# A change to a kernel

A Trainium2 kernel in raw Bass. Each change is traced through the code before it is run; then its result is given, and at the end why.

## The inputs

From the reference program:

~~~python
D_MODEL = 1024
BATCH = 1
SEQ = 512
DEPTH = 1
D_RNN = 1280
N_RNN_BLOCKS = 10
RNN_BLOCK = D_RNN // N_RNN_BLOCKS
RNN_CONV_WIDTH = 4
LRU_C = 8.0
N_HEADS = 8
HEAD_DIM = 128
D_ATTN = N_HEADS * HEAD_DIM
Q_BLOCK = 128
D_FF = 3 * D_MODEL
FFN_CONV_WIDTH = 3
RMS_EPS = 1e-6
SPLIT_SIZES = (D_RNN, D_RNN, D_ATTN, D_ATTN, D_ATTN, N_HEADS, 2 * D_MODEL)
D_IN = sum(SPLIT_SIZES)
N_MOD = 6
kernel_name = "hybrid_rglru_fox_convffn_adaln"
_drawn_inputs = setup_inputs
def setup_inputs(seed: int = 0) -> dict:
    key = jax.random.key(seed)
    ks = iter(jax.random.split(key, 40))
    nrm = lambda shape, s: jax.random.normal(next(ks), shape, jnp.float32) * s
    L = DEPTH
    a0 = jax.random.uniform(next(ks), (L, D_RNN), jnp.float32, 0.9, 0.999)
    return {
        "x": nrm((BATCH, SEQ, D_MODEL), 1.0),
        "c": nrm((BATCH, D_MODEL), 1.0),
        "w_ada": nrm((L, D_MODEL, N_MOD * D_MODEL), D_MODEL ** -0.5),
        "b_ada": nrm((L, N_MOD * D_MODEL), 0.01),
        "g_norm1": 1.0 + nrm((L, D_MODEL), 0.02),
        "w_in": nrm((L, D_MODEL, D_IN), D_MODEL ** -0.5),
        "w_rnn_conv": nrm((L, RNN_CONV_WIDTH, D_RNN), RNN_CONV_WIDTH ** -0.5),
        "b_rnn_conv": nrm((L, D_RNN), 0.01),
        "w_lru_a": nrm((L, N_RNN_BLOCKS, RNN_BLOCK, RNN_BLOCK), RNN_BLOCK ** -0.5),
        "b_lru_a": nrm((L, D_RNN), 0.01),
        "w_lru_i": nrm((L, N_RNN_BLOCKS, RNN_BLOCK, RNN_BLOCK), RNN_BLOCK ** -0.5),
        "b_lru_i": nrm((L, D_RNN), 0.01),
        "lru_lambda": jnp.log(a0) - jnp.log1p(-a0),
        "b_fgate": 3.0 + nrm((L, N_HEADS), 0.1),
        "w_proj_rnn": nrm((L, D_RNN, D_MODEL), D_RNN ** -0.5),
        "w_proj_attn": nrm((L, D_ATTN, D_MODEL), D_ATTN ** -0.5),
        "w_out": nrm((L, D_MODEL, D_MODEL), D_MODEL ** -0.5),
        "g_norm2": 1.0 + nrm((L, D_MODEL), 0.02),
        "w_ffn_up": nrm((L, D_MODEL, 2 * D_FF), D_MODEL ** -0.5),
        "w_ffn_conv": nrm((L, FFN_CONV_WIDTH, D_FF), FFN_CONV_WIDTH ** -0.5),
        "b_ffn_conv": nrm((L, D_FF), 0.01),
        "w_ffn_down": nrm((L, D_FF, D_MODEL), D_FF ** -0.5),
        "w_ada_final": nrm((D_MODEL, 2 * D_MODEL), D_MODEL ** -0.5),
        "b_ada_final": nrm((2 * D_MODEL,), 0.01),
        "g_final": 1.0 + nrm((D_MODEL,), 0.02),
    }
def setup_inputs(seed=0):
    import zlib
    import numpy as np
    out = dict(_drawn_inputs(seed))
    spreads = {}
    factors = {'b_ada': 3.691,
     'g_norm1': 5.088,
     'b_rnn_conv': 8.0,
     'b_lru_a': 35.389,
     'b_lru_i': 31.582,
     'b_fgate': 64.0,
     'g_norm2': 4.952,
     'b_ffn_conv': 37.322,
     'b_ada_final': 5.46,
     'g_final': 9.714}
    for name, (base, spread) in spreads.items():
        noise = np.random.default_rng([zlib.crc32(name.encode()), seed]).standard_normal(out[name].shape)
        drawn = base * np.exp(spread * noise) if base else spread * noise
        out[name] = __import__('jax').numpy.asarray(drawn.astype(out[name].dtype))
    for name, factor in factors.items():
        out[name] = (out[name] * factor).astype(out[name].dtype)
    return out
~~~

## The kernel

This version passes the check below. Parts that the changes do not touch are left out, as marked.

~~~python
import concourse.bass as bass
from concourse import mybir
from contextlib import ExitStack
FP32 = mybir.dt.float32
F32R = mybir.dt.float32r
BF16 = mybir.dt.bfloat16
ACT = mybir.ActivationFunctionType
ALU = mybir.AluOpType
AX_X = mybir.AxisListType.X
ds = bass.ds
P = 128
T = 512
NB = T // P
D = 1024
KD = D // P
DR = 1280
NR = DR // P
H = 8
# ... lines 19 to 23 left out
RING = 2
ARENA_KB = 206
COL_XR, COL_GR = 0, DR
COL_Q = 2 * DR
COL_K, COL_V = COL_Q + D, COL_Q + 2 * D
# ... lines 29 to 32 left out
C_MIX = C_RNN + NR
C_ATT = C_MIX + 2 * KD
C_PRA = C_ATT + 4 * H // 2
# ... lines 36 to 53 left out
def hybrid_block(nc, x, c, w_ada, b_ada, g_norm1, w_in, w_rnn_conv, b_rnn_conv, w_lru_a, b_lru_a,
# ... lines 55 to 58 left out
    with ctx:
# ... lines 60 to 64 left out
        def at(name, kb, shape, dtype=FP32):
            return nc.alloc_sbuf_tensor_at(name, shape, dtype, offset=base + int(kb * KB))
        HI, LO = 0, 1
        h = at("h", 0, [P, 2, KD, T], F32R)
        wsplit = at("wsplit", 32, [P, RING, 2, 2048], F32R)
        wraw = at("wraw", 64, [P, RING, 2048])
# ... lines 71 to 109 left out
        vh = at("vh", 170, [P, 2, NB, 2 * P], F32R)
# ... lines 111 to 113 left out
        xn = at("xn", 178, [P, 2, D])
        htmp2 = at("htmp2", 186, [P, 2, T])
        g1row = at("g1row", 194, [P, D])
# ... lines 117 to 119 left out
        wraw_x = at("wraw_x", 80, [P, 2, 2048])
        wsplit_x = at("wsplit_x", 0, [P, 2, 2, 2048], F32R)
        act_x = at("act_x", 144, [P, 4, 2, T], F32R)
        bc = at("bc", 178, [P, 3, D])
        g_rows = at("g_rows", 190, [P, D])
# ... lines 125 to 132 stand in the diff
        ones = at("ones", 200.5, [P, P])
        identb = at("identb", 201, [P, P], BF16)
        maskb = at("maskb", 201.25, [P, P], BF16)
# ... lines 136 to 144 stand in the diff
        cact, csig, ccol = cols(0, KD), cols(8, KD), cols(152, KD)
        gs1 = cols(16, KD)
        gs2 = cols(24, KD)
        ss1, rs1 = cols(32, NB), cols(36, NB)
        ms2, rs2 = cols(40, NB), cols(44, NB)
# ... lines 150 to 159 left out
        ps = ctx.enter_context(nc.psum_tensor("ps", [P, 8, T], FP32))
        nF_dram = nc.dram_tensor("nF_dram", [H, T], FP32).ap()
        w_in_v = w_in[0].rearrange("(k p) n -> p k n", p=P)
# ... lines 163 to 175 left out
        small_loaded = sem("small_loaded")
        x_loaded = [sem(f"x_loaded{b}") for b in range(NB)]
        w_loaded = [sem(f"w_loaded{s}") for s in range(RING)]
# ... lines 179 to 185 left out
        g1_loaded = sem("g1_loaded")
        wo_loaded = [sem(f"wo_loaded{n}") for n in range(2)]
        nF_stored = sem("nF_stored")
# ... lines 189 to 193 left out
        w_hi = sem("w_hi")
        w_lo = sem("w_lo")
        w_used = sem("w_used")
        tile0 = sem("tile0")
        newton_step = sem("newton_step")
        consts = sem("consts")
# ... lines 200 to 222 left out
        fw_hi = sem("fw_hi")
        fw_lo = sem("fw_lo")
        fl_mm = sem("fl_mm")
        fl_step = sem("fl_step")
        fl_act = sem("fl_act")
        nFq_mm = sem("nFq_mm")
# ... lines 229 to 247 left out
        mixa_done = sem("mixa_done")
        siga_done = sem("siga_done")
        att_hi = sem("att_hi")
        att_lo = sem("att_lo")
# ... lines 252 to 304 left out
        def landed(c0, i=0, stride=2):
            return 16 * (c0 // 2 + 1) + 8 * stride * i
        def whole(c0, i=0, stride=2):
            return c0 + RING + 1 + stride * i
        def first(c0, i=0, stride=2):
            return c0 + 1 - (2 * KD if c0 >= C_ATT - 4 else 0) - (2 if c0 >= C_UP else 0) + stride * i
# ... lines 311 to 333 left out
        def _(sp):
            def load(c0, i, src, k, n, stride=2):
                s = c0 % 2
                sp.wait_ge(w_lo, c0 + 1 + stride * i)
                sp.dma_start(wraw[:, s, 0:k * n].rearrange("p (k n) -> p k n", k=k), src)\
                  .then_inc(w_loaded[s], 16)
            def load_ada(idx, src, raw=(ada_raw[:, 0], ada_raw[:, 1])):
                for s in range(2):
                    sp.wait_ge(ada_part, 8 * (idx - N_START) + ADA_FIRST + 4 * s - 4)
                    sp.dma_start(raw[s], src[:, 4 * s:4 * s + 4, :]).then_inc(ada_loaded[s], 16)
# ... lines 344 to 346 left out
            def cols_of(v, col, n):
                return v[:, :, ds(col, n)]
            def load_first(n):
                g, v, q = n // 4, n // 2 % 2, n % 2
                if n >= 6:
                    sp.wait_ge(ada_mm, 1)
# ... lines 353 to 355 left out
            def load_half(raw, col, half, loaded):
                sp.dma_start(raw[:, 1024 * half:1024 * half + 1024].rearrange("p (k n) -> p k n", k=4),
                             cols_of(w_in_v, col, 256)[:, 4 * half:4 * half + 4, :]).then_inc(loaded, 16)
            sp.dma_start(ccol, c[0].rearrange("(k p) -> p k", p=P), allow_slow_non_contiguous=True)\
              .then_inc(c_loaded, 16)
            for b in range(NB):
                sp.dma_start(x_nat[:, b], x_v[:, b]).then_inc(x_loaded[b], 16)
            def rows(a, r0, src, n):
                sp.dma_start(vrows[r0:r0 + n, a], src).then_inc(vec_loaded, 16)
# ... lines 365 to 374 left out
            load_half(wraw[:, 1], COL_GR, 0, wh_loaded[1])
            load_half(wraw[:, 0], COL_XR + 256, 0, wh_loaded[0])
            for n in range(4, 8):
                load_first(n)
            load_half(wraw_r0, COL_XR, 1, wr0_loaded[1])
# ... lines 380 to 386 stand in the diff
            sp.wait_ge(ada_mm, 2)
            load_lru(ds(0, 2))
            load(C_RNN + 1, 1, cols_of(w_in_v, COL_GR + 256, 256), KD, 256)
            sp.wait_ge(lru_lo, 2)
            load_lru(ds(2, 2))
            with sp.Fori(2, NR // 2) as i:
                load(C_RNN, i, cols_of(w_in_v, COL_XR + 256 * i, 256), KD, 256)
                load(C_RNN + 1, i, cols_of(w_in_v, COL_GR + 256 * i, 256), KD, 256)
                sp.wait_ge(lru_lo, 1 + i)
                load_lru(ds(2 * i, 2))
            load(C_MIX, 0, cols_of(w_in_v, COL_MR, P), KD, P)
            load(C_MIX + 1, 0, cols_of(w_in_v, COL_MR + P, P), KD, P)
            with sp.Fori(0, KD - 2) as j:
                load(C_MIX + 2, j, cols_of(w_pr_v, P * j, P), NR, P)
                load(C_MIX + 3, j, cols_of(w_in_v, COL_MR + 2 * P + P * j, P), KD, P)
            load(C_MIX + 14, 0, cols_of(w_pr_v, 6 * P, P), NR, P)
            load(C_MIX + 15, 0, cols_of(w_pr_v, 7 * P, P), NR, P)
            load_ada2(4)
            def load_nF(i4):
# ... lines 406 to 422 stand in the diff
                sp.wait_ge(s_add, 2 * i4)
                load_nF(i4)
            for i in range(1, H // 2):
                load_step(4 * i)
                if i < H // 2 - 1:
                    load_ada2(2 * i + 4)
            load(C_PRA - 1, 0, cols_of(w_in_v, COL_MA + 768, 256), KD, 256)
            for cc in range(4):
                load(C_PRA + cc, 0, cols_of(w_pa_v, 256 * cc, 256), KD, 256)
            for half in range(2):
                load(C_OUT + half, 0, w_out_v[:, 0:4, T * half:T * half + T], 4, T)
            sp.wait_ge(pv_mm, H)
            for half in range(2):
                sp.dma_start(wraw_o[:, half].rearrange("p (k n) -> p k n", k=4),
                             w_out_v[:, 4:8, T * half:T * half + T]).then_inc(wo_loaded[half], 16)
            sp.wait_ge(w_used, whole(C_PRA + 3))
            sp.dma_start(x1_nat[:, :, :], x_v).then_inc(xr_loaded, 16)
# ... lines 440 to 456 left out
            sp.wait_ge(act_lo, 8)
# ... lines 458 to 462 left out
            for b in range(NB):
                for half in range(2):
                    sp.wait_ge(o_done, 2 * b + half + 1)
                    cs = slice(T * half, T * half + T)
                    sp.dma_start(out_v[:, b, cs], o_nat[:, b, cs]).then_inc(out_stored, 16)
            sp.wait_ge(out_stored, 16 * 2 * NB)
        @block.gpsimd
        def _(pool):
            pool.memset(ident[:, :], 0.0).then_inc(consts, 1)
            pool.memset(maskb[:, :], 0.0).then_inc(consts, 1)
            pool.wait_ge(consts, 2)
            pool.affine_select(out=ident[:, :], in_=ident[:, :], compare_op=ALU.not_equal, fill=1.0,
                               base=0, pattern=[[-1, P]], channel_multiplier=1).then_inc(consts, 1)
            pool.affine_select(out=maskb[:, :], in_=maskb[:, :], compare_op=ALU.is_ge, fill=MASKED,
                               base=0, pattern=[[-1, P]], channel_multiplier=1).then_inc(consts, 1)
# ... lines 478 to 484 left out
        def _(ae):
            def hi(c0, i=0, n=2048, stride=2):
                s = c0 % 2
                ae.wait_ge(w_loaded[s], landed(c0, i, stride))
                ae.wait_ge(w_used, c0 + 1 + stride * i)
                ae.activation(wsplit[:, s, HI, 0:n], wraw[:, s, 0:n], ACT.Copy).then_inc(w_hi, 1)
# ... lines 491 to 497 left out
            ae.wait_ge(consts, 6)
# ... lines 499 to 506 left out
            def xn1(b):
                ae.wait_ge(newton_step, 3)
                ae.activation(x_nat[:, b], x_nat[:, b], ACT.Copy, scale=rs1[:, b:b + 1]).then_inc(xn1_done, 1)
# ... lines 510 to 523 left out
            def hi_half(split, raw, half, loaded, count=16):
                ae.wait_ge(loaded, count)
                sl = slice(1024 * half, 1024 * half + 1024)
                ae.activation(split[:, HI, sl], raw[:, sl], ACT.Copy).then_inc(w_hi if half else wh_hi, 1)
            def h_high(k):
# ... lines 529 to 533 left out
                ae.activation(h[:, HI, k], htmp[:, k % 2], ACT.Copy).then_inc(h_hi, 1)
            hi_half(wsplit_r0, wraw_r0, 0, wr0_loaded[0])
            hi_half(wsplit[:, 1], wraw[:, 1], 0, wh_loaded[1])
            ae.wait_ge(xT_copied, 2 * NB)
            for k in range(4):
                h_high(k)
            hi_half(wsplit[:, 0], wraw[:, 0], 0, wh_loaded[0])
            hi_half(wsplit_r0, wraw_r0, 1, wr0_loaded[1])
            hi_half(wsplit[:, 1], wraw[:, 1], 1, w_loaded[1], landed(C_RNN + 1))
# ... lines 543 to 551 stand in the diff
                wait_from(ae, xr_part, 4 * i + 2 * t - 2)
                wait_from(ae, ix_done, 2 * i + t - 1)
                if t == 0:
                    ae.wait_ge(tile0, first(C_RNN, i))
                else:
                    ae.wait_ge(w_used, whole(C_RNN, i))
                ae.activation(xc[:, t], ps[:, t + (4 if isinstance(i, int) and i == 0 else 0), :], ACT.Identity,
                              scale=vec[:, ds(V_CW + 3 * NR + t + 2 * i, 1)],
                              bias=vec[:, ds(V_CB + t + 2 * i, 1)]).then_inc(conv0, 1)
            def lru_high(i):
                ae.wait_ge(lru_loaded, 32 + 32 * i)
                wait_from(ae, gate_mm, 4 * i)
                ae.activation(lru_w[:, HI].rearrange("p a n d -> p (a n d)"),
                              lru_raw[:, :].rearrange("p a n d -> p (a n d)"), ACT.Copy)\
                  .then_inc(lru_hi, 1)
            def gates_first(i):
# ... lines 568 to 580 left out
                for t in range(2):
                    if t == 0:
                        ae.wait_ge(tile0, first(C_RNN + 1, i))
                    else:
                        ae.wait_ge(w_used, whole(C_RNN + 1, i))
# ... lines 586 to 615 left out
            def branch_gate(j, c0, i=0):
                ae.wait_ge(w_used, whole(c0, i))
# ... lines 618 to 620 left out
            hi(C_MIX + 1, 0, KD * P)
            gates_first(i)
            gates_exp(i, (0,))
            hi(C_MIX + 2, 0, NR * P)
            gates_exp(i, (1,))
            gates_sqrt(i)
            ae.wait_ge(ix_done, NR)
            branch_gate(0, C_MIX)
            branch_gate(1, C_MIX + 1)
            with ae.Fori(0, KD - 2) as j:
                hi(C_MIX + 3, j, KD * P)
# ... lines 632 to 644 stand in the diff
                    ae.wait_ge(w_used, whole(c0, i, 4))
                ae.activation(qk[:, t, which, HI], ps[:, t, :], ACT.Copy,
                              scale=SCALE if which == 0 else 1.0).then_inc(att_hi, 1)
            def v_hi(i, half):
                if half == 0:
                    ae.wait_ge(tile0, first(C_ATT + 2, i, 4))
                else:
# ... lines 652 to 657 stand in the diff
                else:
                    ae.wait_ge(w_used, whole(C_ATT - 1, i, 4))
                ae.activation(sig_a[:, 2 * (i - 1) + t], ps[:, t, :], ACT.Sigmoid).then_inc(siga_done, 1)
            def exps(i, t):
                for turn, qb in enumerate(S_ORDER):
                    pr = prob[:, t, P_AT[qb]:P_AT[qb] + P * (qb + 1)]
                    ae.wait_ge(s_max, 8 * (i - 1) + 4 * t + turn + 1)
                    ae.activation(pr, pr, ACT.Exp, bias=nmx[:, t, qb:qb + 1],
                                  accum_out=psum_row[:, t, qb:qb + 1]).then_inc(p_exp, 1)
            def probs_hi(i, t):
                for g, (bank, a, n, to) in enumerate(PT_EVAC):
                    ae.wait_ge(t_mm, 6 * (i - 1) + 3 * t + g + 1)
                    ae.activation(pt[:, HI, to:to + n], ps[:, bank, a:a + n], ACT.Copy).then_inc(pt_hi, 1)
            def y_hi(i, t):
                ae.wait_ge(pv_mm, 2 * (i - 1) + t + 1)
                ae.activation(yatt[:, HI, 2 * (i - 1) + t], ps[:, 7, :], ACT.Copy).then_inc(ya_hi, 1)
            def att_step(i):
# ... lines 675 to 680 left out
                hi(C_ATT + 1, i, stride=4)
# ... lines 682 to 685 left out
                hi(C_ATT + 2, i, stride=4)
                y_hi(i, 1)
                qk_hi(i, 0, 1)
                qk_hi(i, 1, 1)
                hi(C_ATT + 3, i, stride=4)
# ... lines 691 to 704 stand in the diff
            hi(C_PRA)
            exps(last, 0)
            gate_a(last, 0)
            exps(last, 1)
            gate_a(last, 1)
            probs_hi(last, 0)
            hi(C_PRA + 1)
# ... lines 712 to 714 left out
            def out_hi(half):
                ae.wait_ge(o_gated, half + 1)
                hi(C_OUT + half)
            for cc in range(4):
# ... lines 719 to 722 left out
                for t in range(2):
                    jt = 2 * cc + t
                    ae.wait_ge(mb_add, jt + 1)
                    ae.activation(h[:, HI, jt], mt[:, t], ACT.Copy).then_inc(mb_hi, 1)
            out_hi(1)
            for half in range(2):
                ae.wait_ge(ox_gated, half + 1)
                ae.activation(wsplit_o[:, half, HI], wraw_o[:, half], ACT.Copy).then_inc(ox_hi, 1)
# ... lines 731 to 740 left out
            def h2_high(b):
                for half in range(2):
# ... lines 743 to 751 left out
                    ae.activation(h[:, HI, 4 * half:4 * half + 4, P * b:P * b + P],
                                  htmp2[:, half].rearrange("p (k t) -> p k t", k=4), ACT.Copy).then_inc(h2_hi, 1)
# ... lines 754 to 816 left out
        def _(ve):
            F = FP32
            def lo(c0, i=0, n=2048, stride=2):
                s = c0 % 2
                ve.wait_ge(w_hi, c0 + 1 + stride * i)
                ve.tensor_tensor(wsplit[:, s, LO, 0:n], wraw[:, s, 0:n],
                                 wsplit[:, s, HI, 0:n].bitcast(F), ALU.subtract).then_inc(w_lo, 1)
# ... lines 824 to 878 left out
            def ada2(idx, k0, k1):
                ada_some(idx, k0, k1, ada2_raw, ada2_acc)
            def ada2_halves(idx):
                ada_halves(idx, ada2_acc, ada2_split)
# ... lines 883 to 898 left out
            def ada_store_row(idx):
                ve.wait_ge(ada_mm, idx + 1)
                row = bc[:, :, :].rearrange("p v d -> p (v d)")[:, ds(T * idx - T * N_COLS, T)]
                ve.tensor_tensor(row, ps[:, 6, :], row, ALU.add).then_inc(ada_out, 1)
# ... lines 903 to 912 left out
            ve.sem_inc(w_lo, RING)
            ve.sem_inc(w_loaded[0], 16)
# ... lines 915 to 922 left out
            ve.tensor_scalar(ss1, ss1, 1.0 / D, EPS, ALU.mult, ALU.add).then_inc(ms1_mean, 1)
# ... lines 924 to 927 left out
            def lo_half(n, split, raw, half):
                ve.wait_ge(w_hi if half else wh_hi, n + 1)
                sl = slice(1024 * half, 1024 * half + 1024)
                ve.tensor_tensor(split[:, LO, sl], raw[:, sl], split[:, HI, sl].bitcast(F),
                                 ALU.subtract).then_inc(w_lo if half else wh_lo, 1)
            def h_low(k):
                ve.wait_ge(h_hi, k + 1)
                ve.tensor_tensor(h[:, LO, k], htmp[:, k % 2], h[:, HI, k].bitcast(F), ALU.subtract).then_inc(h_lo, 1)
# ... lines 936 to 943 left out
            lo_half(1, wsplit[:, 1], wraw[:, 1], 0)
# ... lines 945 to 948 left out
            lo_half(2, wsplit[:, 0], wraw[:, 0], 0)
            ada_first_sums(1, 1)
            lo_half(0, wsplit_r0, wraw_r0, 1)
            ada_first_store(1)
            h_low(4)
            h_low(5)
            lo_half(1, wsplit[:, 1], wraw[:, 1], 1)
# ... lines 956 to 964 stand in the diff
                    if d > 1:
                        ve.wait_ge(conv_tap, 6 * i + 3 * t + d - 1)
                    bank = t + (4 if isinstance(i, int) and i == 0 else 0)
                    ve.scalar_tensor_tensor(xc[:, t, d:T], ps[:, bank, 0:T - d],
                                            vec[:, ds(V_CW + (3 - d) * NR + t + 2 * i, 1)], xc[:, t, d:T],
                                            ALU.mult, ALU.add).then_inc(conv_tap, 1)
            def xr_split(i, t):
# ... lines 972 to 975 left out
                ve.tensor_tensor(xrs[:, t, LO], xc[:, t], xrs[:, t, HI].bitcast(F), ALU.subtract)\
# ... lines 977 to 983 left out
            def decay(i, pair=(0, 1)):
# ... lines 985 to 989 left out
                for t in pair:
                    ve.wait_ge(na_done, 2 * i + t + 1)
                    ve.tensor_scalar(a_[:, t], ev[:, t], -1.0, 1.0, ALU.mult, ALU.add).then_inc(a_done, 1)
# ... lines 993 to 1009 left out
            def y_split(i, t):
# ... lines 1011 to 1017 left out
                ve.tensor_tensor(yrnn[:, LO, 2 * i + t], g_[:, t], yrnn[:, HI, 2 * i + t].bitcast(F),
                                 ALU.subtract).then_inc(y_part, 1)
# ... lines 1020 to 1041 left out
            def lam_do(ins):
                nonlocal n
                ins.then_inc(lam_step, 1)
# ... lines 1045 to 1068 left out
            lo(C_MIX + 2, 0, NR * P)
# ... lines 1070 to 1074 left out
            def gate_product(j, c0, i=0):
                ve.wait_ge(sigr_done, j + 1)
                ve.wait_ge(w_used, whole(c0, i))
                ve.tensor_tensor(merged_a[:, j], ps[:, 2 if c0 != C_MIX + 15 else 1, :], merged_a[:, j], ALU.mult)\
                  .then_inc(mixa_done, 1)
            with ve.Fori(0, KD - 2) as j:
                lo(C_MIX + 3, j, KD * P)
# ... lines 1082 to 1110 stand in the diff
                  .then_inc(att_lo, 1)
            def v_lo(i, half):
                ve.wait_ge(att_hi, 5 + half + 6 * i)
                sl = slice(2 * half, 2 * half + 2)
# ... lines 1115 to 1120 stand in the diff
                for turn, qb in enumerate(S_ORDER):
                    n = P * (qb + 1)
                    bank, a = S_AT[qb]
                    pr = prob[:, t, P_AT[qb]:P_AT[qb] + n]
                    ve.wait_ge(s_mm, 8 * (i - 1) + 4 * t + S_READY[turn])
                    ve.scalar_tensor_tensor(pr, ps[:, bank, a:a + n], nFq[:, qb, ds(2 * (i - 1) + t, 1)],
                                            nFb[:, t, 0:n], ALU.subtract, ALU.add).then_inc(s_add, 1)
# ... lines 1128 to 1136 left out
            def probs_lo(i, t):
                for g, (bank, a, n, to) in enumerate(PT_EVAC):
                    ve.wait_ge(pt_hi, 6 * (i - 1) + 3 * t + g + 1)
                    ve.tensor_tensor(pt[:, LO, to:to + n], ps[:, bank, a:a + n],
                                     pt[:, HI, to:to + n].bitcast(F), ALU.subtract).then_inc(pt_lo, 1)
            def y_lo(i, t):
                ve.wait_ge(ya_hi, 2 * (i - 1) + t + 1)
                ve.tensor_tensor(yatt[:, LO, 2 * (i - 1) + t], ps[:, 7, :],
                                 yatt[:, HI, 2 * (i - 1) + t].bitcast(F), ALU.subtract).then_inc(ya_lo, 1)
            def att_step(i, sums=True):
# ... lines 1147 to 1166 left out
                if sums:
                    ada2(a, 4, 7)
                qk_lo(i, 0, 1)
                if sums:
                    ada2(a, 7, 8)
                    ada2_halves(a)
                    ada2(b, 0, 3)
                qk_lo(i, 1, 1)
                lo(C_ATT + 3, i, stride=4)
                if sums:
                    ada_store(a, 7, ada2_diag, a + 1)
                v_lo(i, 0)
                if sums:
                    ada2(b, 3, 8)
                    ada2_halves(b)
# ... lines 1182 to 1203 stand in the diff
            last = H // 2
            scores_add(last, 0)
            lo(C_PRA)
            probs_norm(last, 0)
            scores_add(last, 1)
            probs_norm(last, 1)
            probs_lo(last, 0)
            lo(C_PRA + 1)
# ... lines 1212 to 1214 left out
            def gate_out(half):
                ve.wait_ge(w_loaded[half], landed(C_OUT + half))
                w = wraw[:, half].rearrange("p (k n) -> p k n", k=4)
                row = g1row[:, T * half:T * half + T].rearrange("p (a n) -> p a n", a=1)
                ve.tensor_tensor(w, w, row.broadcast_to([P, 4, T]), ALU.mult).then_inc(o_gated, 1)
            def gate_out_x(half):
# ... lines 1221 to 1223 left out
                ve.tensor_tensor(w, w, row.broadcast_to([P, 4, T]), ALU.mult).then_inc(ox_gated, 1)
            def out_lo_x(half):
                ve.wait_ge(ox_hi, half + 1)
                ve.tensor_tensor(wsplit_o[:, half, LO], wraw_o[:, half], wsplit_o[:, half, HI].bitcast(F),
                                 ALU.subtract).then_inc(ox_lo, 1)
            for cc in range(4):
# ... lines 1230 to 1236 left out
                for t in range(2):
                    jt = 2 * cc + t
                    wait_from(ve, mb_lo, jt - 1)
                    if t == 0:
                        ve.wait_ge(tile0, first(C_PRA + cc))
                    else:
                        ve.wait_ge(w_used, whole(C_PRA + cc))
# ... lines 1244 to 1247 left out
                    ve.tensor_tensor(mt[:, t], mt[:, t], merged_a[:, jt], ALU.add).then_inc(mb_add, 1)
# ... lines 1249 to 1253 left out
            ve.scalar_tensor_tensor(gs2, mod[:, M_SC2:M_SC2 + KD], 1.0, vec[:, V_G2:V_G2 + KD],
                                    ALU.add, ALU.mult).then_inc(gs_done, 1)
# ... lines 1256 to 1397 left out
        def _(te):
            def mm3(dst, lhs, rhs, start, stop):
                te.matmul(dst, lhs(LO), rhs(HI), start=start, stop=False)
                te.matmul(dst, lhs(HI), rhs(LO), start=False, stop=False)
                return te.matmul(dst, lhs(HI), rhs(HI), start=False, stop=stop)
            def w_tile(s, k, t, n):
                return lambda part: wsplit[:, s, part, k * n + P * t:k * n + P * t + P]
            def features(x_, k):
                return lambda part: x_[:, part, k]
            def project(c0, x_, bank, t, n=256, kk=KD, ready=None):
                for k in range(kk):
                    if ready:
                        ready(k)
                    ins = mm3(ps[:, bank, :], w_tile(c0 % 2, k, t, n), features(x_, k), k == 0, k == kk - 1)
                return ins
            def project2(split, x_, bank, k0, k1, ready):
                for k in range(k0, k1):
                    ready(k)
                    for t in range(2):
                        ins = mm3(ps[:, bank + t, :],
# ... lines 1418 to 1433 left out
            def ada_first_total(g, v):
# ... lines 1435 to 1437 left out
                for j in range(4):
                    at_ = 4 * g + j
                    ins = te.matmul(ps[:, 7 - v, at_:at_ + 1], (ada_acc, ada_acc2)[v][:, P * j:P * j + P], ones[:, 0:1],
# ... lines 1441 to 1452 left out
            def x_transposes(b):
# ... lines 1454 to 1456 left out
                for half in range(2):
                    for j in range(4):
                        k = 4 * half + j
                        ins = te.transpose(ps[:, 2 + 2 * (b % 2) + half, P * j:P * j + P],
# ... lines 1461 to 1486 left out
            def rnn_gates(i):
                te.wait_ge(lru_lo, 2 + i)
                wait_from(te, sig_done, 4 * i)
                for t in range(2):
                    te.wait_ge(xr_part, 4 * i + 2 * t + 2)
                    for g in range(2):
                        mm3(ps[:, 4 + 2 * g + t, :], lambda part: lru_w[:, part, g, t],
                            lambda part: xrs[:, t, part], True, True).then_inc(gate_mm, 1)
            def rnn_step(i):
                te.wait_ge(w_lo, whole(C_RNN, i))
                te.wait_ge(conv_tap, 6 * i)
                project(C_RNN, h, 0, 0).then_inc(tile0, 1)
                project(C_RNN, h, 1, 1).then_inc(w_used, 1)
                te.wait_ge(w_lo, whole(C_RNN + 1, i))
                te.wait_ge(gelu_done, 2 * i)
                project(C_RNN + 1, h, 2, 0).then_inc(tile0, 1)
                project(C_RNN + 1, h, 3, 1).then_inc(w_used, 1)
# ... lines 1504 to 1513 left out
            te.wait_ge(w_lo, whole(C_RNN))
            project2(wsplit_r0, h, 4, 4, KD, lambda k: te.wait_ge(h_lo, k + 1))
            te.wait_ge(w_lo, whole(C_RNN + 1))
            project2(wsplit[:, 1], h, 2, 4, KD, lambda k: te.wait_ge(h_lo, k + 1))
            rnn_gates(0)
            te.wait_ge(w_lo, whole(C_RNN, 1))
            project2(wsplit[:, 0], h, 0, 4, KD, lambda k: te.wait_ge(h_lo, k + 1))
            te.wait_ge(w_lo, whole(C_RNN + 1, 1))
            te.wait_ge(gelu_done, 2)
            project(C_RNN + 1, h, 2, 0).then_inc(tile0, 1)
            project(C_RNN + 1, h, 3, 1).then_inc(w_used, 1)
# ... lines 1525 to 1527 left out
            def gate_mr(c0, bank, i=0):
                te.wait_ge(w_lo, whole(c0, i))
                project(c0, h, bank, 0, P).then_inc(w_used, 1)
            def proj_rnn(c0, bank, i=0, y_ready=None):
                te.wait_ge(w_lo, whole(c0, i))
                project(c0, yrnn, bank, 0, P, NR, y_ready).then_inc(w_used, 1)
            te.wait_ge(conv_tap, 3 * NR)
# ... lines 1535 to 1544 stand in the diff
            with te.Fori(1, KD - 2) as j:
                te.wait_ge(mixa_done, j)
                proj_rnn(C_MIX + 2, 2, j)
                te.wait_ge(sigr_done, j + 2)
                gate_mr(C_MIX + 3, 0, j)
# ... lines 1550 to 1561 stand in the diff
            def v_proj(i):
                te.wait_ge(w_lo, whole(C_ATT + 2, i, 4))
                s = C_ATT % 2
                for b in range(NB):
                    if b % 2 == 0:
                        te.wait_ge(att_lo, 3 + b // 2 + 6 * i)
                    for k in range(KD):
                        ins = mm3(ps[:, b // 2, 256 * (b % 2):256 * (b % 2) + 256],
                                  lambda part: h[:, part, k, P * b:P * b + P],
                                  lambda part: wsplit[:, s, part, 256 * k:256 * k + 256], k == 0, k == KD - 1)
# ... lines 1572 to 1577 stand in the diff
                te.wait_ge(att_lo, 6 * (i - 1) + 5 + t)
                project(C_ATT - 1, h, t, t).then_inc(tile0 if t == 0 else w_used, 1)
# ... lines 1580 to 1587 stand in the diff
                    mm3(ps[:, bank, a:a + n], lambda part: qk[:, t, 0, part, P * qb:P * qb + P],
                        lambda part: qk[:, t, 1, part, 0:n], True, False)
                    te.matmul(ps[:, bank, a + n - P:a + n], identb[:, :], maskb[:, :], start=False, stop=True)\
                      .then_inc(s_mm, 1)
            def prob_transposes(i, t):
                te.wait_ge(p_norm, 8 * (i - 1) + 4 * t + 4)
                for kbs in ((0,), (1, 3), (2,)):
                    if kbs == (2,) and t == 0:
                        te.wait_ge(s_add, 8 * (i - 1) + 8)
                    for kb in kbs:
                        bank, a, _ = PT_AT[kb]
                        for qb in range(kb, NB):
                            at_ = a + P * (qb - kb)
                            pcol = P_AT[qb] + P * kb
                            ins = te.transpose(ps[:, bank, at_:at_ + P], prob[:, t, pcol:pcol + P], ident[:, :])
                    ins.then_inc(t_mm, 1)
            def weighted(i, t):
                te.wait_ge(pt_lo, 6 * (i - 1) + 3 * t + 3)
                if t == 0:
                    te.wait_ge(ada_out, min(2 * i + 4, 10) if isinstance(i, int) else 2 * i + 4)
                if t == 1:
                    te.wait_ge(ya_lo, 2 * (i - 1) + 1)
                for kb in range(NB):
                    n = T - P * kb
                    a = PT_AT[kb][2]
                    ins = mm3(ps[:, 7, P * kb:T], lambda part: vh[:, part, kb, P * t:P * t + P],
                              lambda part: pt[:, part, a:a + n], kb == 0, kb == NB - 1)
                ins.then_inc(pv_mm, 1)
            def att_step(i, sums=True):
# ... lines 1617 to 1629 left out
                te.wait_ge(att_lo, 6 * i + 1)
                qk_proj(i, 1, 0)
                te.wait_ge(att_lo, 6 * i + 2)
                qk_proj(i, 1, 1)
                if sums:
                    te.wait_ge(ya_lo, 2 * i)
# ... lines 1636 to 1650 stand in the diff
            last = H // 2
            scores(last, 0)
            gate_proj(last, 0)
            scores(last, 1)
            gate_proj(last, 1)
            def pra_first(k0, k1, t):
                for k in range(k0, k1):
                    te.wait_ge(ya_lo, k + 1)
                    ins = mm3(ps[:, t, :], w_tile(C_PRA % 2, k, t, 256), features(yatt, k), k == 0, k == KD - 1)
                return ins
            te.wait_ge(w_lo, whole(C_PRA))
# ... lines 1662 to 1671 left out
            for t in range(2):
                pra_first(H - 1, H, t).then_inc(tile0 if t == 0 else w_used, 1)
            for cc in range(1, 4):
                te.wait_ge(w_lo, whole(C_PRA + cc))
                for t in range(2):
                    jt = 2 * cc + t
                    if cc == 1:
                        te.wait_ge(s_add, 4 * H)
                    else:
                        te.wait_ge(mb_mul, jt - 3)
                    project(C_PRA + cc, yatt, 2 * (cc % 2) + t, t).then_inc(tile0 if t == 0 else w_used, 1)
            def out_chunk(half):
                te.wait_ge(w_lo, whole(C_OUT + half))
                for b in (2, 3, 0, 1):
                    if b < 2:
                        te.wait_ge(mb_mul, 2 * b + half + 5)
                    for k in range(4):
                        if b == 2 and half == 0:
                            te.wait_ge(mb_lo, k + 1)
                        ins = mm3(ps[:, 2 * b + half, :], lambda part: h[:, part, k, P * b:P * b + P],
                                  lambda part: wsplit[:, half, part, T * k:T * k + T], k == 0, False)
                ins.then_inc(w_used, 1)
            def out_block(b):
                for half in range(2):
                    te.wait_ge(ox_lo, half + 1)
                    for k in range(4, KD):
                        ins = mm3(ps[:, 2 * b + half, :], lambda part: h[:, part, k, P * b:P * b + P],
                                  lambda part: wsplit_o[:, half, part, T * (k - 4):T * (k - 4) + T],
                                  False, k == KD - 1)
                    ins.then_inc(out_mm, 1)
            def xn_transposes(b):
                for half in range(2):
                    te.wait_ge(xn_done, 2 * b + half + 1)
                    for j in range(4):
                        k = 4 * half + j
                        ins = te.transpose(ps[:, 2 * b + half, P * j:P * j + P], xn[:, b % 2, P * k:P * k + P],
# ... lines 1708 to 1725 left out
            def up_half(c0, bank, t, a):
                for k in range(KD):
                    ins = mm3(ps[:, bank, a:a + 256], w_tile(c0 % 2, k, t, 256),
# ... lines 1729 to 1750 left out
            def down_chunk(c0, i=0, start=False):
                te.wait_ge(w_lo, whole(c0, i))
                te.wait_ge(act_lo, 2 * (c0 - C_DOWN) + 2 + 4 * i)
                for u in range(2):
                    for b in (2, 3, 0, 1):
# ... lines 1756 to 1759 left out
                        for half in range(2):
                            ins = down_half(c0 % 2, u, b, half, start and u == 0, False)
# ... lines 1762 to 1773 left out
            for b in range(NB):
                for half in range(2):
                    for u in range(2):
                        down_half((C_END - 1) % 2, u, b, half, False, False)
                    for n in range(2):
# ... lines 1779 to 1781 left out
                        for u in range(2):
                            ins = down_half_x(n, u, b, half, n == 1 and u == 1)
# ... lines 1784 to 1801 left out
~~~

## The check

Each version is built for the chip and then run in the instruction-level simulator with its race detector on. The run must end, and the outputs must be finite and agree with the reference within bounds. A version can fail by a data race, a semaphore race, a deadlock, NaN or inf, wrong values, a read of memory that it has not written, or a refusal by the build. The simulator fills memory that was never written with NaN and refuses most reads of bytes that still belong to an earlier tile. The race detector takes semaphore waits and drains, with what follows from them, as order. Queue order serves between TensorE's matmuls and transposes, except in the row-tile case below; on another engine it does not order a compute instruction's write after an earlier compute instruction's read, whatever the distance. It also counts as data races, when nothing orders them, two engines on one PSUM bank and 32-partition quadrant, reads included; two matmuls from different row tiles of one tiling mode into one bank and quadrant; and two Pool instructions in which different Q7 cores both read or both write the same 16 partitions, the cores being counted from each operand's start partition. A wait on an engine's compute instruction covers its earlier compute instructions. Most reads of SBUF or PSUM bytes last written under another tensor's name are refused, padding included.

## Change 1, to the kernel above

~~~diff
--- before.py
+++ after.py
@@ -125,8 +125,6 @@
         o_nat = at("o_nat", 80, [P, NB, D])
         x2 = at("x2", 96, [P, NB, D])
         nF = at("nF", 192, [H, T])
-        fl1 = at("fl1", 194, [H, T])
-        fl2 = at("fl2", 196, [H, T])
         onesrow = at("onesrow", 198, [H, T])
         vrows = at("vrows", 192, [P, 3, P])
         ident = at("ident", 200, [P, P])
@@ -136,9 +134,11 @@
         vec = at("vec", 201.5, [P, V_END])
         mod = at("mod", 203, [P, 5 * KD])
         fw = at("fw", 203.25, [P, KD, H])
-        fws = at("fws", 203.5, [P, 2, KD, H], F32R)
+        vw = [at("vw_hi", 160, [P, KD, 256 + H], F32R), at("vw_lo", 178, [P, KD, 256 + H], F32R)]
+        fl1 = at("fl1", 203.5, [P, NB, H])
+        fl2 = at("fl2", 203.75, [P, NB, H])
         nFq = at("nFq", 204, [P, NB, H])
-        bfg = at("bfg", 204.125, [H, 1])
+        bfg = at("bfg", 204.125, [P, H])
         small = at("small", 204.25, [P, 160])
         def cols(a, n):
             return small[:, a:a + n]
@@ -380,7 +380,8 @@
             load_half(wraw[:, 1], COL_GR, 1, w_loaded[1])
             load_half(wraw[:, 0], COL_XR + 256, 1, w_loaded[0])
             sp.dma_start(fw[:, :, :], w_in_v[:, :, COL_FL:COL_FL + H]).then_inc(small_loaded, 16)
-            sp.dma_start(bfg[:, :], b_fgate[0].rearrange("(h a) -> h a", a=1)).then_inc(small_loaded, 16)
+            sp.dma_start(bfg[:, :], b_fgate[0].rearrange("(a h) -> a h", a=1).broadcast_to([P, H]))\
+              .then_inc(small_loaded, 16)
             def load_lru(blocks):
                 sp.dma_start(lru_raw[:, 0], w_la_v[:, blocks, :]).then_inc(lru_loaded, 16)
                 sp.dma_start(lru_raw[:, 1], w_li_v[:, blocks, :]).then_inc(lru_loaded, 16)
@@ -406,17 +407,18 @@
                 row = nF_dram.rearrange("(a h) t -> a (h t)", a=1)[:, ds(i4 * (T // 2), 2 * T)]
                 sp.dma_start(nFb[:, :, :].rearrange("p h t -> p (h t)"), row.broadcast_to([P, 2 * T]))\
                   .then_inc(nF_loaded, 16)
-            load(C_ATT, 0, cols_of(w_in_v, COL_Q, 256), KD, 256)
-            load(C_ATT + 1, 0, cols_of(w_in_v, COL_K, 256), KD, 256)
-            load(C_ATT + 2, 0, cols_of(w_in_v, COL_V, 256), KD, 256)
-            sp.wait_ge(fl_step, 6)
-            sp.dma_start(nF_dram, nF[:, :]).then_inc(nF_stored, 16)
-            sp.wait_ge(nF_stored, 16)
-            load_nF(0)
+            load(C_ATT, 0, cols_of(w_in_v, COL_V, 256), KD, 256)
+            load(C_ATT + 1, 0, cols_of(w_in_v, COL_Q, 256), KD, 256)
+            load(C_ATT + 2, 0, cols_of(w_in_v, COL_K, 256), KD, 256)
             sp.dma_start(g1row[:, :], b_ada[:, 2 * D:3 * D].broadcast_to([P, D])).then_inc(g1_loaded, 16)
             def load_step(i4):
                 load(C_ATT - 1, i4, cols_of(w_in_v, COL_MA - 256 + 64 * i4, 256), KD, 256, 1)
                 load_ada2(i4 // 2 + 3)
+                if i4 == 4:
+                    sp.wait_ge(fl_step, 7)
+                    sp.dma_start(nF_dram, nF[:, :]).then_inc(nF_stored, 16)
+                    sp.wait_ge(nF_stored, 16)
+                    load_nF(0)
                 load(C_ATT, i4, cols_of(w_in_v, COL_Q + 64 * i4, 256), KD, 256, 1)
                 load(C_ATT + 1, i4, cols_of(w_in_v, COL_K + 64 * i4, 256), KD, 256, 1)
                 load(C_ATT + 2, i4, cols_of(w_in_v, COL_V + 64 * i4, 256), KD, 256, 1)
@@ -543,9 +545,6 @@
             for k in range(4, KD):
                 h_high(k)
             hi_half(wsplit[:, 0], wraw[:, 0], 1, w_loaded[0], landed(C_RNN + 2))
-            ae.wait_ge(small_loaded, 32)
-            ae.activation(fws[:, HI].rearrange("p k h -> p (k h)"),
-                          fw[:, :, :].rearrange("p k h -> p (k h)"), ACT.Copy).then_inc(fw_hi, 1)
             ae.wait_ge(lam_step, 1)
             ae.activation(lam_e, lam_a, ACT.Exp).then_inc(lam_exp, 1)
             def conv_first(i, t):
@@ -632,13 +631,14 @@
                 hi(C_MIX + 4, j, NR * P)
                 branch_gate(j + 2, C_MIX + 3, j)
             hi(C_MIX + 15, 0, NR * P)
-            ae.wait_ge(fl_step, 2)
-            ae.activation(fl2[:, :], fl2[:, :], ACT.Exp).then_inc(fl_act, 1)
-            ae.wait_ge(fl_step, 3)
-            ae.activation(fl2[:, :], fl2[:, :], ACT.Ln).then_inc(fl_act, 1)
-            hi(C_ATT)
+            ae.wait_ge(w_loaded[C_ATT % 2], landed(C_ATT))
+            ae.wait_ge(w_used, C_ATT + 1)
+            ae.activation(vw[HI][:, :, 0:256], wraw[:, C_ATT % 2].rearrange("p (k n) -> p k n", k=KD), ACT.Copy)\
+              .then_inc(w_hi, 1)
+            ae.wait_ge(small_loaded, 32)
+            ae.activation(vw[HI][:, :, 256:256 + H], fw[:, :, :], ACT.Copy).then_inc(fw_hi, 1)
             def qk_hi(i, t, which):
-                c0 = C_ATT + which
+                c0 = C_ATT + which + (1 if isinstance(i, int) and i == 0 else 0)
                 if t == 0:
                     ae.wait_ge(tile0, first(c0, i, 4))
                 else:
@@ -652,6 +652,13 @@
                     ae.wait_ge(w_used, whole(C_ATT + 2, i, 4))
                 ae.activation(vh[:, HI, 2 * half:2 * half + 2].rearrange("p b d -> p (b d)"),
                               ps[:, half, :], ACT.Copy).then_inc(att_hi, 1)
+            def v_first_hi(half):
+                if half == 0:
+                    ae.wait_ge(tile0, first(C_ATT))
+                else:
+                    ae.wait_ge(w_used, whole(C_ATT))
+                ae.activation(vh[:, HI, 2 * half:2 * half + 2], ps[:, 2 * half:2 * half + 2, 0:256], ACT.Copy)\
+                  .then_inc(att_hi, 1)
             def gate_a(i, t):
                 if t == 0:
                     ae.wait_ge(tile0, first(C_ATT - 1, i, 4))
@@ -691,14 +698,18 @@
                 v_hi(i, 0)
                 v_hi(i, 1)
             hi(C_ATT + 1)
+            v_first_hi(0)
+            v_first_hi(1)
+            ae.wait_ge(fl_step, 3)
+            ae.activation(fl2[:, :, :], fl2[:, :, :], ACT.Exp).then_inc(fl_act, 1)
+            ae.wait_ge(fl_step, 4)
+            ae.activation(fl2[:, :, :], fl2[:, :, :], ACT.Ln).then_inc(fl_act, 1)
+            hi(C_ATT + 2)
             qk_hi(0, 0, 0)
             qk_hi(0, 1, 0)
-            hi(C_ATT + 2)
+            hi(C_ATT + 3)
             qk_hi(0, 0, 1)
             qk_hi(0, 1, 1)
-            hi(C_ATT + 3)
-            v_hi(0, 0)
-            v_hi(0, 1)
             with ae.Fori(1, H // 2) as i:
                 att_step(i)
             last = H // 2
@@ -956,9 +967,6 @@
             h_low(6)
             h_low(7)
             lo_half(2, wsplit[:, 0], wraw[:, 0], 1)
-            ve.wait_ge(fw_hi, 1)
-            ve.tensor_tensor(fws[:, LO].rearrange("p k h -> p (k h)"), fw[:, :, :].rearrange("p k h -> p (k h)"),
-                             fws[:, HI].rearrange("p k h -> p (k h)").bitcast(F), ALU.subtract).then_inc(fw_lo, 1)
             def conv(i, t):
                 ve.wait_ge(conv0, 2 * i + t + 1)
                 for d in range(1, 4):
@@ -1082,29 +1090,16 @@
                 gate_product(j, C_MIX + 2, j)
                 lo(C_MIX + 4, j, NR * P)
             lo(C_MIX + 15, 0, NR * P)
-            ve.wait_ge(fl_mm, 1)
-            ve.wait_ge(small_loaded, 32)
-            ve.wait_ge(consts, 7)
-            ve.tensor_scalar(fl1[:, :], ps[0:H, 3, :], bfg[:, 0:1], None, ALU.add).then_inc(fl_step, 1)
-            ve.wait_ge(fl_step, 1)
-            ve.scalar_tensor_tensor(fl2[:, :], fl1[:, :], -1.0, fl1[:, :], ALU.mult, ALU.min).then_inc(fl_step, 1)
-            ve.wait_ge(fl_act, 1)
-            ve.tensor_scalar(fl2[:, :], fl2[:, :], 1.0, None, ALU.add).then_inc(fl_step, 1)
-            ve.tensor_scalar(fl1[:, :], fl1[:, :], 0.0, None, ALU.min).then_inc(fl_step, 1)
-            ve.wait_ge(fl_act, 2)
-            ve.wait_ge(fl_step, 4)
-            ve.tensor_tensor(fl1[:, :], fl2[:, :], fl1[:, :], ALU.subtract).then_inc(fl_step, 1)
-            ve.wait_ge(fl_step, 5)
-            ve.tensor_tensor_scan(nF[:, :], onesrow[:, :], fl1[:, :], 0.0, ALU.mult, ALU.add)\
-              .then_inc(fl_step, 1)
             gate_product(KD - 2, C_MIX + 14)
-            lo(C_ATT)
+            ve.wait_ge(w_hi, C_ATT + 1)
+            ve.tensor_tensor(vw[LO][:, :, 0:256], wraw[:, C_ATT % 2].rearrange("p (k n) -> p k n", k=KD),
+                             vw[HI][:, :, 0:256].bitcast(F), ALU.subtract).then_inc(w_lo, 1)
+            ve.wait_ge(fw_hi, 1)
+            ve.tensor_tensor(vw[LO][:, :, 256:256 + H], fw[:, :, :], vw[HI][:, :, 256:256 + H].bitcast(F),
+                             ALU.subtract).then_inc(fw_lo, 1)
             gate_product(KD - 1, C_MIX + 15)
-            ve.wait_ge(nFq_mm, 1)
-            ve.tensor_copy(nFq[:, :, :].rearrange("p b h -> p (b h)"), ps[:, 3, 0:NB * H]).then_inc(fl_step, 1)
-            ve.wait_ge(fl_step, 7)
             def qk_lo(i, t, which):
-                n0 = 1 + 2 * which + t
+                n0 = 1 + 2 * which + t + (2 if isinstance(i, int) and i == 0 else 0)
                 ve.wait_ge(att_hi, n0 + 6 * i)
                 ve.scalar_tensor_tensor(qk[:, t, which, LO], ps[:, t, :], SCALE if which == 0 else 1.0,
                                         qk[:, t, which, HI].bitcast(F), ALU.mult, ALU.subtract)\
@@ -1115,6 +1110,16 @@
                 ve.tensor_tensor(vh[:, LO, sl].rearrange("p b d -> p (b d)"), ps[:, half, :],
                                  vh[:, HI, sl].rearrange("p b d -> p (b d)").bitcast(F), ALU.subtract)\
                   .then_inc(att_lo, 1)
+            def v_first_lo(half):
+                two = slice(2 * half, 2 * half + 2)
+                ve.wait_ge(att_hi, 1 + half)
+                ve.tensor_tensor(vh[:, LO, two], ps[:, two, 0:256], vh[:, HI, two].bitcast(F), ALU.subtract)\
+                  .then_inc(att_lo, 1)
+                if half == 0:
+                    ve.wait_ge(small_loaded, 32)
+                ve.tensor_tensor(fl1[:, two], ps[:, two, 256:256 + H],
+                                 bfg[:, :].rearrange("p (a h) -> p a h", a=1).broadcast_to([P, 2, H]), ALU.add)\
+                  .then_inc(fl_step, 1)
             def scores_add(i, t):
                 if t == 0:
                     ve.wait_ge(nF_loaded, 16 * i)
@@ -1182,22 +1187,38 @@
                 v_lo(i, 1)
             lo(C_ATT + 1)
             ada2(4, 0, 4)
+            v_first_lo(0)
+            ada2(4, 4, 7)
+            v_first_lo(1)
+            ve.wait_ge(fl_step, 2)
+            ve.scalar_tensor_tensor(fl2[:, :, :], fl1[:, :, :], -1.0, fl1[:, :, :], ALU.mult, ALU.min)\
+              .then_inc(fl_step, 1)
+            ada2(4, 7, 8)
+            ve.wait_ge(fl_act, 1)
+            ve.tensor_scalar(fl2[:, :, :], fl2[:, :, :], 1.0, None, ALU.add).then_inc(fl_step, 1)
+            ve.tensor_scalar(fl1[:, :, :], fl1[:, :, :], 0.0, None, ALU.min).then_inc(fl_step, 1)
+            ada2_halves(4)
+            ve.wait_ge(fl_act, 2)
+            ve.wait_ge(fl_step, 5)
+            ve.tensor_tensor(fl1[:, :, :], fl2[:, :, :], fl1[:, :, :], ALU.subtract).then_inc(fl_step, 1)
+            lo(C_ATT + 2)
             qk_lo(0, 0, 0)
+            ada2(5, 0, 3)
             qk_lo(0, 1, 0)
-            lo(C_ATT + 2)
-            ada2(4, 4, 7)
+            ve.wait_ge(fl_mm, 1)
+            ve.wait_ge(consts, 7)
+            ve.tensor_tensor_scan(nF[:, :], onesrow[:, :], ps[0:H, 3, :], 0.0, ALU.mult, ALU.add)\
+              .then_inc(fl_step, 1)
+            lo(C_ATT + 3)
             qk_lo(0, 0, 1)
-            ada2(4, 7, 8)
-            ada2_halves(4)
-            ada2(5, 0, 3)
-            qk_lo(0, 1, 1)
-            lo(C_ATT + 3)
+            ve.wait_ge(nFq_mm, 1)
+            ve.tensor_copy(nFq[:, :, :].rearrange("p b h -> p (b h)"), ps[:, 2, 0:NB * H]).then_inc(fl_step, 1)
+            ve.wait_ge(fl_step, 8)
+            ada2(5, 3, 8)
             ve.wait_ge(g1_loaded, 16)
             gate1_store(4, 0)
-            v_lo(0, 0)
-            ada2(5, 3, 8)
             ada2_halves(5)
-            v_lo(0, 1)
+            qk_lo(0, 1, 1)
             with ve.Fori(1, H // 2 - 1) as i:
                 att_step(i)
             att_step(H // 2 - 1, sums=False)
@@ -1535,10 +1556,6 @@
             gate_mr(C_MIX, 0)
             gate_mr(C_MIX + 1, 1)
             te.wait_ge(gelu_done, NR)
-            te.wait_ge(fw_lo, 1)
-            for k in range(KD):
-                ins = mm3(ps[0:H, 3, :], lambda part: fws[:, part, k], features(h, k), k == 0, k == KD - 1)
-            ins.then_inc(fl_mm, 1)
             proj_rnn(C_MIX + 2, 2, 0, lambda k: te.wait_ge(y_part, 2 * k + 2))
             te.wait_ge(sigr_done, 2)
             gate_mr(C_MIX + 3, 0)
@@ -1550,12 +1567,8 @@
             te.wait_ge(mixa_done, KD - 2)
             proj_rnn(C_MIX + 14, 2)
             proj_rnn(C_MIX + 15, 1)
-            te.wait_ge(fl_step, 6)
-            for b in range(NB):
-                ins = te.transpose(ps[:, 3, H * b:H * b + H], nF[:, P * b:P * b + P], ident[0:H, 0:H])
-            ins.then_inc(nFq_mm, 1)
             def qk_proj(i, which, t):
-                c0 = C_ATT + which
+                c0 = C_ATT + which + (1 if isinstance(i, int) and i == 0 else 0)
                 if t == 0:
                     te.wait_ge(w_lo, whole(c0, i, 4))
                 project(c0, h, t, t).then_inc(tile0 if t == 0 else w_used, 1)
@@ -1572,6 +1585,16 @@
                     if b == 1:
                         ins.then_inc(tile0, 1)
                 ins.then_inc(w_used, 1)
+            def v_first():
+                te.wait_ge(w_lo, whole(C_ATT))
+                te.wait_ge(fw_lo, 1)
+                for b in range(NB):
+                    for k in range(KD):
+                        ins = mm3(ps[:, b, 0:256 + H], lambda part: h[:, part, k, P * b:P * b + P],
+                                  lambda part: vw[part][:, k], k == 0, k == KD - 1)
+                    if b == 1:
+                        ins.then_inc(tile0, 1)
+                ins.then_inc(w_used, 1)
             def gate_proj(i, t):
                 if t == 0:
                     te.wait_ge(w_lo, whole(C_ATT - 1, i, 4))
@@ -1580,8 +1603,9 @@
             def scores(i, t):
                 te.wait_ge(att_lo, 6 * (i - 1) + 4)
                 if t == 1:
+                    te.wait_ge(att_lo, 6 * i)
                     te.wait_ge(s_add, 8 * (i - 1) + 4)
-                te.wait_ge(fl_step, 7)
+                te.wait_ge(fl_step, 8)
                 for qb in S_ORDER:
                     n = P * (qb + 1)
                     bank, a = S_AT[qb]
@@ -1636,15 +1660,27 @@
                     ada_total(2 * i + 4, 7, ada2_split)
                 v_proj(i)
             te.wait_ge(sigr_done, KD)
+            te.wait_ge(mixa_done, KD)
+            v_first()
+            te.wait_ge(att_lo, 1)
+            te.wait_ge(fl_step, 1)
             qk_proj(0, 0, 0)
-            te.wait_ge(mixa_done, KD)
             qk_proj(0, 0, 1)
-            te.wait_ge(att_lo, 1)
+            te.wait_ge(att_lo, 2)
+            te.wait_ge(fl_step, 6)
+            for b in range(NB):
+                ins = te.transpose(ps[0:H, 3, P * b:P * b + P], fl1[:, b], ident[:, :])
+            ins.then_inc(fl_mm, 1)
+            te.wait_ge(att_lo, 3)
             qk_proj(0, 1, 0)
-            te.wait_ge(att_lo, 2)
+            te.wait_ge(fl_step, 7)
+            for b in range(NB):
+                ins = te.transpose(ps[:, 2, H * b:H * b + H], nF[:, P * b:P * b + P], ident[0:H, 0:H])
+            ins.then_inc(nFq_mm, 1)
+            te.wait_ge(att_lo, 4)
             qk_proj(0, 1, 1)
             ada_total(4, 7, ada2_split)
-            v_proj(0)
+            te.wait_ge(att_lo, 5)
             with te.Fori(1, H // 2 - 1) as i:
                 att_step(i)
             att_step(H // 2 - 1, sums=False)
~~~

### Trace

1. Hunks in order.
- fl1/fl2 leave 194 and 196 KB.
- vw (list, 160 and 178 KB), fl1, fl2 `[P, NB, H]` at 203.5 and 203.75, and bfg `[P, H]` replace fws.
- bfg's DMA becomes a broadcast.
- SP loads V, Q, K as C_ATT, +1, +2. The nF store and `load_nF(0)` move into `load_step(4)`, behind `fl_step` 7.
- ACT: the fws copy goes; vw HI, fw_hi, `v_first_hi`, then Exp/Ln.
- VE: the fws LO goes; vw LO, `v_first_lo`, the fl chain, scan, nFq copy from bank 2.
- TensorE: the early fl matmul goes; `v_first` on banks 0-3, transposes in banks 3 and 2, new waits in `scores`.

2. Space. Each vw is 8*264*4 = 8448 B, so vw_hi spans 160 to 168.25 KB and vw_lo 178 to 186.25. vh spans 170 to 178, clear of both. fl1 is 128 B (203.5 to 203.625), fl2 ends at 203.875, nFq spans 204 to 204.125, and bfg's 32 B end before small at 204.25. fw ends at 203.5. No live overlap among the printed names.

3. Who held 160 to 168.25 and 178 to 186.25 before? Lines 71 to 109 are left out, so the tenants cannot be named. ACT writes vw_hi after `ae.wait_ge(w_used, C_ATT + 1)`, which is whole(C_ATT-2). That lies behind `proj_rnn(C_MIX + 2, 2, 0, lambda k: te.wait_ge(y_part, 2 * k + 2))`, so all y splits of the recurrence are complete. VE's LO write follows `w_hi`, behind the same chain. RNN scratch is therefore closed. A tenant still live then, such as yrnn for C_MIX+15, cannot be excluded from print.
Later tenants that wait on `s_mm` or `t_mm` come after `v_first` in TensorE's in-order stream.

4. Are vw's bytes written before reading? Columns 0:256 come under w_hi/w_lo and 256:264 under fw_hi/fw_lo. `v_first` waits `whole(C_ATT)` and `fw_lo` 1. VE waits each HI before its LO. fw is covered by `small_loaded` 32, which needs both DMAs in full. The outputs are F32R as elsewhere. All 264 columns are covered under vw's own names.

5. PSUM before `v_first`. Waits are `sigr_done` KD (banks 0, 1) and `mixa_done` KD (banks 2, 1). Bank 3's earlier gelu input is covered by `te.wait_ge(gelu_done, NR)`. Each b takes its own bank, 264 fp32, under 512, so no group clears another's bits.

6. Readers of banks 0-3. tile0 fires on b = 1; ACT `v_first_hi(0)` then reads banks 0, 1 while TensorE writes 2, 3. w_used fires at b = 3 for `v_first_hi(1)`. VE waits `att_hi` 1, then 2. Reading two banks in one instruction is allowed by the Trainium skill's advanced details. VE takes one PSUM input in each instruction.
Does `qk_proj(0,0,0)` overwrite bank 0 too early? It waits `att_lo` 1 and `fl_step` 1, covering both VE reads; ACT's read lies behind att_lo 1. Banks 0 and 1 are clear.

7. Count `fl_step`: v_first_lo gives 1 and 2, -|f| gives 3, +1 gives 4, min gives 5, subtract 6, scan 7, nFq copy 8. ACT Exp waits 3, Ln waits 4. VE's in-place min on fl1 comes after `fl_act` 1, which proves step 3's read complete. Subtract waits `fl_act` 2 and `fl_step` 5. SP waits 7 and scores 8. The counts agree, and no write-after-read in the chain rests on queue order.

8. Transposes. fl1[:, b] is `[128, 8]` with a 128 identity into `ps[0:H, 3, ...]`, after `att_lo` 2 and `fl_step` 6, so bank 3's readers are done. The scan waits `fl_mm`, and `consts` 7 for onesrow. nF `[8, 128]` with ident[0:H, 0:H] goes into bank 2 after `fl_step` 7, so earlier matmuls and reads there are complete through VE. A transpose overwrites and keeps the other columns' data. Values: min(-f, f), Exp, +1, Ln, minus min(f, 0) is softplus(-f), and the scan sums it over T as before.

9. att counts for i = 0: v gives 1, 2; q gives 3, 4; k gives 5, 6. qk_lo's n0 = 1+2*which+t+2 gives 3 to 6. VE issues lo(0,0,0), (0,1,0), (0,0,1), (0,1,1), ascending. `qk_proj(0,1,0)` waits 3 and `(0,1,1)` waits 4: right banks.
`scores(1,0)` needs entries 3 and 5; its own wait says 4, a suspicion. `te.wait_ge(att_lo, 5)` before the loop closes it. `scores(1,1)` waits 6. `gate_proj(1,t)` waits 5+t, the k lo of bank t. For i = 2, att_lo 12 is reached by `v_lo(1,1)` in the step before; the last needs 24 = 6 + 3*6. All reachable.

10. Chunk slots. C_ATT+1 and C_ATT+2 use slot c0 % 2, and first/whole are each met by one tile0 and one w_used per chunk. `hi(C_ATT+2)` waits w_used C_ATT+3, which is `v_first`. SP's load of C_ATT+2 into wraw waits w_lo C_ATT+3, after the vw LO read. For i = 1 the stride of 4 resumes at C_ATT+3 for the gate, +4 q, +5 k, +6 v. Consistent.

11. Deadlock? SP in `load_step(4)`: loading C_ATT+3 waits w_lo C_ATT+4, from `lo(C_ATT+1)`. `load_ada2(5)` needs the eight parts of idx 4, and `ada2(4, 7, 8)` stands before VE waits `fl_act` 1. Then SP waits `fl_step` 7. Before the scan VE needs `ada2(5, 0, 3)` (loaded just before), `lo(C_ATT+2)` (loaded earlier), and fl_mm, for which TensorE needs only fl_step 6 and q's projection.
ACT's Exp waits fl_step 3, set by VE after `v_first_lo(1)`, and ACT has already issued both v_first_hi. `hi(C_ATT+3)` has its load before SP's wait. The nFq copy waits TensorE's `qk_proj(0,1,0)`, behind att_lo 3. `gate1_store(4, 0)` presumably waits `ada_total(4)`, which follows `qk_proj(0,1,1)`, att_lo 4, already posted. No cycle.

12. Moved loads. g1row (194 to 198) no longer waits for fl steps, and fl1/fl2 have left that range. SP reaches it after w_lo C_ATT+3, hence behind VE's earlier work. `load_nF(0)` reads DRAM after `nF_stored` 16, and `scores_add(1,0)` waits `nF_loaded` 16. `load_nF(4)` still waits s_add 8. nF's store ends before SP goes on.

13. ada reorder. `ada2(5, 3, 8)` now precedes `gate1_store(4, 0)`. The bodies of ada_some, ada_halves and gate1_store are left out. `ada2_halves(4)` precedes ada2(5) and `ada2_halves(5)` follows the store, so ada2_split is not rewritten before the total of idx 4 if the store waits on ada_mm, as the printed `ada_store_row` does.

14. Weighing. No printed line yields a failure; counts, banks and waits were followed to a close. The residual risk is the unseen tenancy of 160 and 178 KB. The riskiest new access is `scores(1,0)` reading qk LO out of the old count order, closed by `te.wait_ge(att_lo, 5)`. The forecast is a pass.

Verdict before the run: it passes the check (chance of passing: 84 in 100).

### Result

The version passed the check. It also gave the right result on a Trainium2 chip.

## Why change 1 passed

A near version deadlocked:

~~~text
DeadlockException: Deadlock detected!
simulate(): machine quiescent with 40 timeline(s) still parked — deadlock:
  core 0 I-1959: parked on SemWait { wait: SyncWait { sync_type: semaphore, id: 122, ant_name: Some("ada_loaded0"), wait_mode: sem_ge_imm, wait_value: Some(32), wait_reg: None }, receive_overhead_ns: 11 }
  core 0 I-250: parked on SemWait { wait: SyncWait { sync_type: semaphore, id: 167, ant_name: Some("fl_step"), wait_mode: sem_ge_imm, wait_value: Some(7), wait_reg: None }, receive_overhead_ns: 0 }
[cut]
~~~

From that version to this one:

~~~diff
--- before.py
+++ after.py
@@ -412,11 +412,12 @@
             load(C_ATT + 2, 0, cols_of(w_in_v, COL_K, 256), KD, 256)
             sp.dma_start(g1row[:, :], b_ada[:, 2 * D:3 * D].broadcast_to([P, D])).then_inc(g1_loaded, 16)
-            sp.wait_ge(fl_step, 7)
-            sp.dma_start(nF_dram, nF[:, :]).then_inc(nF_stored, 16)
-            sp.wait_ge(nF_stored, 16)
-            load_nF(0)
             def load_step(i4):
                 load(C_ATT - 1, i4, cols_of(w_in_v, COL_MA - 256 + 64 * i4, 256), KD, 256, 1)
                 load_ada2(i4 // 2 + 3)
+                if i4 == 4:
+                    sp.wait_ge(fl_step, 7)
+                    sp.dma_start(nF_dram, nF[:, :]).then_inc(nF_stored, 16)
+                    sp.wait_ge(nF_stored, 16)
+                    load_nF(0)
                 load(C_ATT, i4, cols_of(w_in_v, COL_Q + 64 * i4, 256), KD, 256, 1)
                 load(C_ATT + 1, i4, cols_of(w_in_v, COL_K + 64 * i4, 256), KD, 256, 1)
~~~

The likeliest break was SP's order against VE's. VE runs `ada2(5, 0, 3)` before the scan, and the scan is the seventh increment of `fl_step`. SP issues that chunk's DMA in `load_step(4)`: `load_ada2(i4 // 2 + 3)` gives idx 5 for i4 = 4. Here the load stands before `sp.wait_ge(fl_step, 7)`, under `if i4 == 4:`, so SP has issued the data before it parks. The load itself can proceed, since it needs the parts of idx 4, and `ada2(4, 7, 8)` stands ahead of VE's wait on `fl_act`. The chunk load before it waits for `w_lo` at C_ATT + 4, which `lo(C_ATT + 1)` supplies.

The near version put `sp.wait_ge(fl_step, 7)` ahead of `load_step`. Its message shows one instruction parked on `fl_step` at 7, the value SP waits for, and another on `ada_loaded0` at 32, likely VE's `ada2(5, 0, 3)`. SP waits for the scan, and the scan sits behind data that SP has not yet asked for.

The rule comes from the code: an engine executes its waits in program order, so a load placed after a wait cannot feed what that wait needs. The message confirms the cycle. The version with the moved wait passed in the simulator and also on the chip.

The trace in hindsight. The forecast was right. Step 11 decided it: it placed `ada2(5, 0, 3)` before the scan, noted "loaded just before", and traced SP to its `fl_step` 7 wait, which is the very order the near version lacked. Recounted: `fl_step` reaches 8, the scan being 7; q and k take `att_lo` 3 to 6; each of the two vw tensors holds 8448 bytes per partition.

Step 14 ranked `scores(1,0)` as the riskiest access, whereas the near run shows SP's wait order was where a neighbouring version broke. Steps 3 and 13 and the `gate1_store(4, 0)` remark of step 11 rested on left-out lines. The pass settles, for this program, the doubts about the tenants at 160 and 178 KB and the ada order.

To carry over. When a change moves a load queue's wait for a computed value, list every load issued after that wait and check that none feeds work standing ahead of the awaited increment on the computing engine.
